# A change to a kernel

A Trainium2 kernel in raw Bass. Each change is traced through the code before it is run; then its result is given, and at the end why.

## The inputs

From the reference program:

~~~python
D_MODEL = 1024
BATCH = 1
SEQ = 256
DEPTH = 2
N_MIXERS = 2
N_RET_LAYERS = (DEPTH + 1) // 2
N_MLA_LAYERS = DEPTH // 2
MIX_WIDTH = D_MODEL
MEM_LEN = 256
MEM_HEADS = 4
MEM_HEAD_DIM = 64
MEM_WIDTH = MEM_HEADS * MEM_HEAD_DIM
TOK_WIDTH = MIX_WIDTH - MEM_WIDTH
RET_HEADS = 6
RET_DK = 128
RET_DV = TOK_WIDTH // RET_HEADS
RET_CHUNK = 128
RET_IN = 4 * TOK_WIDTH + MEM_WIDTH
MLA_HEADS = 6
MLA_NOPE = 64
MLA_ROPE = 32
MLA_DV = TOK_WIDTH // MLA_HEADS
MLA_Q_RANK = 256
MLA_KV_RANK = 128
MLA_IN = MLA_Q_RANK + MLA_KV_RANK + MLA_ROPE + MEM_WIDTH
MLA_SCALE = (MLA_NOPE + MLA_ROPE) ** -0.5
Q_BLOCK = 128
D_FF = 2816
FFN_RES_WEIGHT = 0.5
ROPE_THETA = 10000.0
NORM_EPS = 1e-6
GRID_W = 64
CTX_LEN = 256
N_EVEN = (DEPTH + 1) // 2
N_ODD = DEPTH // 2
N_MOD = 6
ML_HEADS = 4
ML_DQK = 64
ML_DV = 128
ML_CHUNK = 64
ML_CONV = 3
ML_W = ML_HEADS * ML_DV
DA_HEADS = 4
DA_DQK = 64
DA_DV = 128
DA_W = DA_HEADS * DA_DV
EVEN_IN = sum(EVEN_SIZES)
MIX_W = ML_W + DA_W
WA_HEADS = 16
def setup_inputs(seed=0):
    out = dict(first_inputs(seed))
    for name, value in second_inputs(seed + 1).items():
        if name != "x":
            out[name + "_2"] = value
    return out
def setup_inputs(seed=0):
    import zlib
    import numpy as np
    out = dict(_drawn_inputs(seed))
    spreads = {}
    factors = {'mem_norm': 6.762,
     'ret_head_norm': 3.267,
     'mla_q_norm': 5.276,
     'mla_kv_norm': 3.698,
     'mod_b_2': 4.274,
     'norm1_g_2': 8.0,
     'norm2_g_2': 8.0,
     'ev_ml_conv_b_2': 8.0,
     'ev_ml_norm_g_2': 8.0,
     'ev_da_lam_2': 5.786,
     'ev_da_norm_g_2': 8.0,
     'od_sink_2': 8.0,
     'final_g_2': 2.846}
    for name, (base, spread) in spreads.items():
        noise = np.random.default_rng([zlib.crc32(name.encode()), seed]).standard_normal(out[name].shape)
        drawn = base * np.exp(spread * noise) if base else spread * noise
        out[name] = jnp.asarray(drawn.astype(out[name].dtype))
    for name, factor in factors.items():
        out[name] = (out[name] * factor).astype(out[name].dtype)
    return out
~~~

## The kernel

This version passes the check below. Parts that the changes do not touch are left out, as marked.

~~~python
import math
from contextlib import ExitStack
import numpy as np
import concourse.bass as bass
from concourse import mybir
P = 128
D = 1024
KD = D // P
SEQ = 256
MT = SEQ // P
D_FF = 2816
FT = D_FF // P
# ... lines 13 to 66 left out
    def at(self, n):
        return self.sem, self.base + n
# ... lines 69 to 82 left out
class Core:
    def __init__(self, nc, ctx, ins):
# ... lines 85 to 87 left out
        self.ps = ctx.enter_context(nc.psum_tensor("ps", [P, 8, BANK], FP32))
        self.ident = self.sbuf("ident", [P, P])
# ... lines 90 to 97 left out
        self.orders = {n: Order(ctx.enter_context(nc.semaphore(f"{n}_order"))) for n in ("dve", "act", "pool")}
# ... lines 99 to 126 left out
def stream_weights(K, sp, use):
    end = K.taken + use + RING
    at = 0
    for first, count in K.segments:
        lo, hi = max(K.asked, at), min(end, at + count)
# ... lines 132 to 142 left out
        at += count
    K.asked = max(K.asked, min(end, at))
def load_slot(K, sp, g, row, i=0):
# ... lines 146 to 148 left out
def split_hi(K, act, n, i=0):
# ... lines 150 to 154 left out
def split_lo(K, dve, n, i=0):
    dve.wait_ge(K.sig("hi_made").sem, n + 1 + i * BODY_UNITS)
    hi, lo = K.parts(n)
    dve.tensor_tensor(lo, K.raw(n), hi.bitcast(FP32), ALU.subtract).then_inc(K.sig("unit_split").sem, 1)
def split_ahead(K, eng, split, slot, i=0):
    for m in range(2):
        split(K, eng, 2 * slot + m, i)
def wait_unit(K, pe, n, i=0):
# ... lines 163 to 168 stand in the diff
    return pe.matmul(out, w[1], x[0], start=False, stop=stop)
def split_columns(K, src, pair, quad=None):
    made = K.sig("columns_hi")
    order = K.orders["dve"]
    half = src.shape[1] // 2
    with K.block() as block:
        @block.scalar
        def _(act):
            for k in range(2):
                s = slice(k * half, (k + 1) * half)
                act.activation(pair[:, 0, s], src[:, s], ACT.Copy).then_inc(made.sem, 1)
        @block.vector
        def _(dve):
            for k in range(2):
                s = slice(k * half, (k + 1) * half)
                dve.wait_ge(*made.at(k + 1))
                last = dve.tensor_tensor(pair[:, 1, s], src[:, s], pair[:, 0, s].bitcast(FP32), ALU.subtract)
            order(dve, last)
            if quad is not None:
                add_quad(K, dve, quad)
        if quad is not None:
            @block.tensor
            def _(pe):
                multiply_quad(K, pe, quad)
            @block.gpsimd
            def _(pool):
                move_quads(K, pool, quad)
    made.past(2)
def rstd(K, dve, act, ss, width, squared, mean_done, root_done, n=1, weight=1.0):
# ... lines 198 to 207 left out
    def __init__(self, K, src, pair, gain, reserved, ctx, weight=None, row=None, quad=None):
# ... lines 209 to 220 left out
    return (K.sig(n) for n in ("squared", "mean_done", "root_done", "summed", "scaled", "turned", "high_made", "low_made"))
# ... lines 222 to 256 left out
    rstd(K, dve, None, E.sums[1], D, squared, mean_done, root_done, E.rounds)
    for t in range(MT):
        dve.tensor_scalar(E.xs[:, t, :], E.src[:, t, :], E.sums[1][:, t:t + 1], None, ALU.mult).then_inc(scaled.sem, 1)
    for k in range(KD):
        dve.wait_ge(*high_made.at(k + 1))
        dve.scalar_tensor_tensor(E.pair[:, 1, k, :], E.turned(K, k), E.gain[:, k:k + 1],
                                 E.pair[:, 0, k, :].bitcast(FP32), ALU.mult, ALU.subtract).then_inc(low_made.sem, 1)
def entry_tensor(K, pe, E):
# ... lines 265 to 270 stand in the diff
        for t in range(MT):
            if k == 0:
                pe.wait_ge(*scaled.at(t + 1))
            last = pe.transpose(E.turned(K, k)[:, t * P:(t + 1) * P], E.xs[:, t, k * P:(k + 1) * P], K.ident[:, :])
        last.then_inc(turned.sem, 1)
def entry_gpsimd(K, pool, E):
    if E.weight is not None:
        move_quads(K, pool, E.quad)
# ... lines 279 to 288 left out
        self.K, self.entry = K, entry
# ... lines 290 to 315 left out
class Modulated:
    def __init__(self, K, index, which, layer, norm, src, xs, whole, pair, banks, ready, pooled=False, behind=None):
# ... lines 318 to 325 left out
    def bank(self, K, k):
# ... lines 327 to 349 left out
def turn_tensor(K, pe, E, columns=range(KD)):
    for k in columns:
# ... lines 352 to 355 left out
        for t in range(MT):
            if k == 0:
                pe.wait_ge(*E.scaled.at(t + 1))
            last = pe.transpose(E.bank(K, k)[:, t * P:(t + 1) * P], E.xs[:, t, k * P:(k + 1) * P], K.ident[:, :])
        last.then_inc(E.turned.sem, 1)
def high_parts(K, act, E, columns):
    for k in columns:
        act.wait_ge(*E.turned.at(k + 1))
        act.activation(E.pair[:, 0, k, :], E.bank(K, k), ACT.Identity, bias=E.shift[:, k:k + 1], scale=E.gain[:, k:k + 1])\
           .then_inc(E.high_made.sem, 1)
def whole_columns(K, dve, E, columns):
    for k in columns:
# ... lines 368 to 370 left out
        dve.tensor_scalar(E.whole[:, k % E.whole.shape[1], :], E.bank(K, k), E.gain[:, k:k + 1], E.shift[:, k:k + 1],
# ... lines 372 to 377 left out
def whole_scalar(K, act, E):
    for k in range(KD):
# ... lines 380 to 382 left out
        act.activation(E.whole[:, k % E.whole.shape[1], :], E.bank(K, k), ACT.Identity, bias=E.shift[:, k:k + 1],
# ... lines 384 to 395 left out
        self.made, self.summed, self.stored = (K.sig(f"{n}{index}") for n in ("gated_made", "gated_summed", "gated_stored"))
# ... lines 397 to 412 left out
    K.residual[S.which] = K.scratch[S.which, :, :]
class EvenHead:
    def __init__(self, K, lat, ctx, y, sums, tiles, edges):
        self.K, self.lat, self.ctx, self.y, self.sums, self.tiles, self.edges = K, lat, ctx, y, sums, tiles, edges
        self.turned, self.made, self.summed = K.sig("mods_turned"), K.sig("mods_made"), K.sig("summed")
# ... lines 418 to 420 left out
        K = self.K
# ... lines 422 to 430 left out
        K = self.K
# ... lines 432 to 453 left out
        whole_columns(K, dve, self.ctx, range(4))
        prepare_vector(K, dve, self.lat)
        whole_columns(K, dve, self.ctx, range(4, KD))
        whole_columns(K, dve, self.lat, range(KD))
    def tensor(self, pe):
        K = self.K
        back = 2 * MODS * KD
        pe.wait_ge(K.sig("mods_loaded").sem, 16)
# ... lines 462 to 467 stand in the diff
    def gpsimd(self, pool):
        K = self.K
        for edge in self.edges:
            last = pool.memset(edge, 0.0)
        last.then_inc(K.sig("edges_cleared").sem, 1)
        low_parts_gpsimd(K, pool, self.ctx)
        low_parts_gpsimd(K, pool, self.lat)
        pool.wait_ge(K.sig("edges_cleared").sem, 1)
# ... lines 476 to 484 left out
        K = self.K
# ... lines 486 to 489 left out
class RouteHead:
    def __init__(self, K, E, ahead, mine, other=None):
        self.K, self.E, self.ahead, self.mine, self.other = K, E, ahead, mine, other
        self.sums = [S for S in (mine, other) if S is not None]
        self.below = self.sums[-1]
    def scalar(self, act):
        if not self.ahead:
            prepare_scalar(self.K, act, self.E)
        whole_scalar(self.K, act, self.E)
    def vector(self, dve):
        K, mine, other = self.K, self.mine, self.other
        if mine is not None:
            gate_products(K, dve, mine, range(MT))
            add_products(K, dve, mine)
        if other is not None:
            gate_products(K, dve, other, range(1))
        if not self.ahead:
            prepare_vector(K, dve, self.E)
        parts_vector(K, dve, self.E, range(4))
        if other is not None:
            gate_products(K, dve, other, range(1, MT))
        parts_vector(K, dve, self.E, range(4, KD))
# ... lines 512 to 517 stand in the diff
    def sync(self, sp):
        if self.mine is not None:
            store_sum(self.K, sp, self.mine)
    def sync_end(self, sp):
        K = self.K
        if self.other is not None:
            store_sum(K, sp, self.other)
        for S in self.sums:
# ... lines 526 to 530 left out
        for S in self.sums:
# ... lines 532 to 534 left out
        self.K, self.lat, self.ctx, self.total, self.loads = K, lat, ctx, total, loads
# ... lines 536 to 575 left out
def norm_to_columns(K, src, tiles, width, dst, gain, shift=None, quad=None):
# ... lines 577 to 583 left out
    with ExitStack() as local:
# ... lines 585 to 601 left out
        with K.block() as block:
            @block.scalar
            def _(act):
                for t in range(tiles):
                    last = act.activation(xs[:, t, :], src[:, t, :], ACT.Square, accum_out=ss[:, t:t + 1])
                last.then_inc(squared.sem, 1)
                rstd(K, None, act, ss, width, squared, mean_done, root_done)
                evacuate(act, 1)
            @block.vector
            def _(dve):
                rstd(K, dve, None, ss, width, squared, mean_done, root_done)
                for t in range(tiles):
                    dve.tensor_scalar(xs[:, t, :], src[:, t, :], ss[:, t:t + 1], None, ALU.mult)\
                       .then_inc(scaled.sem, 1)
                evacuate(dve, 0)
                if quad is not None:
                    add_quad(K, dve, quad)
            if quad is not None:
                @block.gpsimd
                def _(pool):
                    move_quads(K, pool, quad)
            @block.tensor
# ... lines 624 to 629 stand in the diff
                        pe.wait_ge(*taken[n % 2].at((n - 8) // 2 + 1))
                    for j in range(per):
                        last = pe.transpose(K.ps[:, n % 8, j * P:(j + 1) * P],
                                            xs[:, t, (k + j) * P:(k + j + 1) * P], K.ident[:, :])
                    last.then_inc(turned.sem, 1)
            @block.sync
            def _(sp):
                stream_weights(K, sp, 0)
    squared.past(1), mean_done.past(1), root_done.past(1), scaled.past(tiles), turned.past(len(groups))
    taken[0].past((len(groups) + 1) // 2), taken[1].past(len(groups) // 2)
def transposes(K, groups):
    turned = K.sig("turned")
    taken = [K.sig("turned_taken_dve"), K.sig("turned_taken_act")]
    with K.block() as block:
        @block.tensor
        def _(pe):
            for n, (sources, dst, factor) in enumerate(groups):
                if n >= 8:
                    pe.wait_ge(*taken[n % 2].at((n - 8) // 2 + 1))
                w = dst.shape[0]
                for j, s in enumerate(sources):
                    last = pe.transpose(K.ps[0:w, n % 8, j * P:(j + 1) * P], s, K.ident[:, :])
                last.then_inc(turned.sem, 1)
# ... lines 653 to 660 left out
        def _(dve):
            evacuate(dve, 0)
        @block.scalar
        def _(act):
            evacuate(act, 1)
    turned.past(len(groups))
    taken[0].past((len(groups) + 1) // 2), taken[1].past(len(groups) // 2)
def turn_columns(K, mix, columns, pair, quad):
    turned, high_made, low_made = K.sig("turned"), K.sig("high_made"), K.sig("low_made")
    with K.block() as block:
        @block.tensor
        def _(pe):
            for k in range(columns):
                for t in range(MT):
                    last = pe.transpose(K.ps[:, k, t * P:(t + 1) * P], mix[:, t, k * P:(k + 1) * P], K.ident[:, :])
                last.then_inc(turned.sem, 1)
            multiply_quad(K, pe, quad)
        @block.gpsimd
        def _(pool):
            move_quads(K, pool, quad)
        @block.scalar
        def _(act):
            for k in range(columns):
                act.wait_ge(*turned.at(k + 1))
                act.activation(pair[:, 0, k, :], K.ps[:, k, 0:SEQ], ACT.Copy).then_inc(high_made.sem, 1)
        @block.vector
        def _(dve):
            for k in range(columns):
                dve.wait_ge(*high_made.at(k + 1))
                dve.tensor_tensor(pair[:, 1, k, :], K.ps[:, k, 0:SEQ], pair[:, 0, k, :].bitcast(FP32), ALU.subtract)\
                   .then_inc(low_made.sem, 1)
            dve.wait_ge(*low_made.at(columns))
            add_quad(K, dve, quad)
# ... lines 694 to 698 left out
def project(K, columns, kt, tiles, n, out, quad=None, head=None, aside=None):
# ... lines 700 to 704 left out
    def bank(c, w):
        flat = K.ps[:, (c % sets) * banks:(c % sets + 1) * banks, :].rearrange("p b (u n) -> p (b u) n", u=2)
        return flat[:, :, 0:w]
    def evacuate(eng, which, split, between, late):
        for c in range(len(chunks) + 1):
# ... lines 710 to 718 left out
            if c >= 1 and (c - 1) % 2 == which:
                c0, w = chunks[c - 1]
                eng.wait_ge(K.sig("unit_used").sem, n0 + 2 * c)
                copy(eng, which, out[:, 0:tiles, c0:c0 + w], bank(c - 1, w)).then_inc(taken[which].sem, 1)
    with K.block() as block:
        @block.sync
        def _(sp):
            if head is not None:
                head.sync(sp)
            stream_weights(K, sp, len(chunks))
            if head is not None:
                head.sync_end(sp)
        if quad is not None:
            @block.gpsimd
            def _(pool):
                move_quads(K, pool, quad)
        if head is not None:
            @block.gpsimd
            def _(pool):
                head.gpsimd(pool)
        @block.tensor
        def _(pe):
# ... lines 741 to 744 left out
            for c, (_, w) in enumerate(chunks):
                if c >= sets:
                    pe.wait_ge(*taken[c % 2].at((c - sets) // 2 + 1))
                for t in range(tiles):
                    for k in range(kt):
# ... lines 750 to 756 left out
                        last = product3(pe, bank(c, w)[:, t, :], [columns[:, m, k, t * P:(t + 1) * P] for m in range(2)],
# ... lines 758 to 763 left out
        def _(dve):
            if head is not None:
                head.vector(dve)
            evacuate(dve, 0, split_lo, head and head.between_vector, head and head.late_vector)
            if quad is not None:
                add_quad(K, dve, quad)
        @block.scalar
        def _(act):
            if head is not None:
                head.scalar(act)
            evacuate(act, 1, split_hi, head and head.between_scalar, head and head.late_scalar)
# ... lines 775 to 787 left out
        def _(sp):
            head.sync(sp)
            stream_weights(K, sp, slots)
            head.sync_end(sp)
        @block.gpsimd
        def _(pool):
            head.gpsimd(pool)
# ... lines 795 to 813 left out
        def _(dve):
            head.vector(dve)
            for c in range(slots):
                split_ahead(K, dve, split_lo, K.taken + c + 1)
# ... lines 818 to 832 left out
def project_to_psum(K, columns, tiles, row=None, loads=()):
# ... lines 834 to 836 left out
        def _(sp):
            if row is not None:
                load_row(K, sp, row)
            for dst, src, signal in loads:
                sp.dma_start(dst, src).then_inc(signal.sem, 16)
            stream_weights(K, sp, 4)
# ... lines 843 to 857 left out
        def _(dve):
            for c in range(4):
                split_ahead(K, dve, split_lo, K.taken + c + 1)
        @block.scalar
        def _(act):
            for c in range(4):
                split_ahead(K, act, split_hi, K.taken + c + 1)
# ... lines 865 to 903 left out
    at = q * QUAD * SLOT_COLS
# ... lines 905 to 920 left out
def feed_forward(K, entry, row, ahead=None, opening=None):
# ... lines 922 to 928 left out
    with ExitStack() as local:
# ... lines 930 to 963 left out
        with K.block() as block:
            @block.sync
            def _(sp):
                if opening is not None:
                    opening.sync(sp)
                load_row(K, sp, row)
                if ahead is not None:
                    sp.dma_start(ahead.src, K.ins["ctx"].rearrange("(t p) d -> p t d", p=P)).then_inc(K.sig("ctx_loaded").sem, 16)
                stream_weights(K, sp, FFN_SLOTS)
            @block.gpsimd
            def _(pool):
                if opening is not None:
                    load_quad(K, pool, 0)
                entry_gpsimd(K, pool, entry)
                if ahead is not None:
                    load_mods(K, pool)
            @block.tensor
            def _(pe):
                if opening is not None:
                    opening.tensor(pe)
                entry_tensor(K, pe, entry)
                def step(f, i):
                    up(pe, f, i, entry if isinstance(i, int) and f == 0 else None)
                    if f:
                        down(pe, f - 1, i)
                steps(pe, step)
                down(pe, FT - 1)
            @block.scalar
            def _(act):
# ... lines 993 to 1011 left out
                if ahead is not None:
                    prepare_scalar(K, act, ahead)
            @block.vector
            def _(dve):
# ... lines 1016 to 1033 left out
                if ahead is not None:
                    prepare_vector(K, dve, ahead)
# ... lines 1036 to 1047 left out
def ffn_layer(K, layer, which, ahead=None, opening=None, **add):
    with ExitStack() as local:
# ... lines 1050 to 1052 left out
        feed_forward(K, entry, 3 * layer + 2 * which, ahead, opening)
ROT = 64 + ROPE // 2
TWO_PI = (6.28125, 0.0019350051879882812, 3.0198628878e-07)
class Opening:
    def __init__(self, K, mem, decay, ctx):
        self.K, self.mem, self.decay = K, mem, decay
# ... lines 1059 to 1069 left out
        K, ins, loaded = self.K, self.K.ins, self.loaded
# ... lines 1071 to 1080 left out
    def scalar(self, act, E):
        K, ins = self.K, self.K.ins
        squared, mean_done, root_done, summed, scaled, turned, high_made, low_made = entry_signals(K)
        act.dma_start(K.ident[:, :], ins["ident"]).then_inc(self.constants.sem, 16)
# ... lines 1085 to 1099 left out
        K = self.K
# ... lines 1101 to 1166 left out
class MemoryHead(NormHead):
# ... lines 1168 to 1171 left out
    def bank(self, k):
        return self.K.ps[:, 4 + k % 4, 0:SEQ]
    def late_tensor(self, pe, c):
        K = self.K
# ... lines 1176 to 1179 left out
        if c in (1, 2):
            for k in range(4 * c - 4, 4 * c):
                for t in range(MT):
                    last = pe.transpose(self.bank(k)[:, t * P:(t + 1) * P], self.mem[:, t, k * P:(k + 1) * P], K.ident[:, :])
                last.then_inc(self.turned.sem, 1)
    def late_scalar(self, act, c):
        if c in (1, 2):
            for k in range(4 * c - 4, 4 * c):
                act.wait_ge(*self.turned.at(k + 1))
                act.activation(self.K.wide[:, 0, k, :], self.bank(k), ACT.Copy, scale=self.gain[:, k:k + 1])\
                   .then_inc(self.high_made.sem, 1)
    def late_vector(self, dve, c):
        if c in (1, 2):
            for k in range(4 * c - 4, 4 * c):
                dve.wait_ge(*self.high_made.at(k + 1))
                dve.scalar_tensor_tensor(self.K.wide[:, 1, k, :], self.bank(k), self.gain[:, k:k + 1],
# ... lines 1196 to 1220 left out
def attend_tensor(K, pe, units, n_maps, lhs, scores_ready, scores_taken, weights_ready, turned, turned_taken,
                  out_ready, out_taken, weights, between=None):
    for step in range(len(units) + 2):
# ... lines 1224 to 1232 left out
        if 0 <= u < len(units):
# ... lines 1234 to 1236 left out
            for b in range(units[u].blocks):
                last = pe.transpose(K.ps[:, 4 + u % 2, b * P:(b + 1) * P], weights[:, u % 2, b * P:(b + 1) * P],
                                    K.ident[:, :])
# ... lines 1240 to 1251 left out
class Two:
    def __init__(self, q, k, v, first, count, t):
        self.q, self.k, self.v = q, k, v
        self.first, self.count, self.t = first, count, t
def attend_columns(K, units, pair):
    DEEP = 3
    order = K.orders["dve"]
    scored, raised, weighed, shared, turned, copied, made, rounded, taken = (K.sig(n) for n in (
        "pair_scored", "pair_raised", "pair_weighed", "pair_shared", "pair_turned", "pair_copied", "pair_made",
        "pair_rounded", "pair_taken"))
    count = len(units)
    with ExitStack() as local:
        exps = K.sbuf("exps", [P, DEEP, 2, SEQ], ctx=local)
        flipped = K.sbuf("turned_weights", [P, 2, 2, SEQ], ctx=local)
        bias = K.sbuf("bias", [P, count, 2], ctx=local)
        sums = K.sbuf("sums", [P, count, 2], ctx=local)
        def scores(i):
            return K.ps[:, i % 2 * 2:i % 2 * 2 + 2, 0:SEQ]
        def result(i, j):
            if units[i].count == 2:
                return K.ps[:, 6 + i % 2, j * P:(j + 1) * P]
            return K.ps[j * MEM_DH:(j + 1) * MEM_DH, 6 + i % 2, 0:P]
        def whole(i):
            return K.ps[:, 6 + i % 2, 0:units[i].count * P].rearrange("p (c n) -> p c n", n=P)
        def part(m, i):
            u = units[i]
            return pair[:, m, u.first:u.first + u.count, u.t * P:(u.t + 1) * P]
        with K.block() as block:
            @block.sync
            def _(sp):
                stream_weights(K, sp, 0)
            @block.tensor
            def _(pe):
                for step in range(count + 3):
                    i = step
                    if i < count:
# ... lines 1288 to 1293 left out
                    if 0 <= i < count:
# ... lines 1295 to 1297 left out
                        for j in range(2):
                            for b in range(MT):
                                last = pe.transpose(K.ps[:, 4 + i % 2, (j * MT + b) * P:(j * MT + b + 1) * P],
                                                    exps[:, i % DEEP, j, b * P:(b + 1) * P], K.ident[:, :])
# ... lines 1302 to 1313 left out
            def _(dve):
                for step in range(count + 4):
                    i = step
                    if i < count:
# ... lines 1318 to 1320 left out
                    if 0 <= i < count:
# ... lines 1322 to 1331 left out
                dve.wait_ge(*taken.at(count))
            @block.scalar
            def _(act):
                for step in range(count + 4):
                    i = step
                    if i < count:
# ... lines 1338 to 1345 left out
                    if 0 <= i < count:
# ... lines 1347 to 1352 left out
                    if 0 <= i < count:
                        act.wait_ge(*made.at(i + 1))
                        act.activation(part(0, i), whole(i), ACT.Copy).then_inc(rounded.sem, 1)
    for signal in (scored, raised, weighed, shared, turned, copied, made, rounded, taken):
        signal.past(count)
# ... lines 1358 to 1378 left out
def normalise_heads(K, y, tiles, heads, gain_row, centred, gate, gate_func, out, weight=1.0, lo=0, quad=None):
    width = heads * DV
    var_done, root_done, gated, row_loaded = (K.sig(n) for n in ("mean_done", "root_done", "gated", "row_loaded"))
    order = K.orders["dve"]
    with ExitStack() as local:
        sq = K.sbuf("sq", [P, tiles, heads, DV], ctx=local)
        row = K.sbuf("row", [P, width], ctx=local)
        with K.block() as block:
            if quad is not None:
# ... lines 1388 to 1393 stand in the diff
            @block.sync
            def _(sp):
                sp.dma_start(row[:, :], broadcast_rows(gain_row, width)).then_inc(row_loaded.sem, 16)
            @block.vector
            def _(dve):
                for t in range(tiles):
                    mu = K.stat[:, 8 * t:8 * t + heads]
# ... lines 1401 to 1424 left out
            def _(act):
                if gate is not None:
                    act.activation(gate, gate, gate_func).then_inc(gated.sem, 1)
                act.wait_ge(*var_done.at(1))
                for t in range(tiles):
                    var = K.stat[:, 32 + 7 * t:32 + 7 * t + heads]
                    last = act.activation(var, var, ACT.Sqrt)
                last.then_inc(root_done.sem, 1)
# ... lines 1433 to 1435 left out
def retention(K, rows, decay, mix):
# ... lines 1437 to 1439 left out
    lag_loaded = K.sig("lag_loaded")
    with ExitStack() as local:
        q = K.sbuf("ret_q", [P, HEADS, SEQ], ctx=local)
        k = K.sbuf("ret_k", [P, HEADS, SEQ], ctx=local)
        with ExitStack() as inner:
            tmp = K.sbuf("rot_tmp", [P, 4, TOK // 2], ctx=inner)
            quad = next_quad(K)
            with K.block() as block:
# ... lines 1448 to 1453 stand in the diff
                @block.vector
                def _(dve):
                    rotate(K, dve, q4, 64, K.sin[:, :, 0:64], K.cos[:, :, 0:64], tmp)
                    rotate(K, dve, k4, 64, K.sin[:, :, 0:64], K.cos[:, :, 0:64], tmp)
                    order(dve, dve.tensor_scalar(k4, k4, DV ** -0.5, None, ALU.mult))
                    add_quad(K, dve, quad)
        transposes(K, [([x4[:, t, h, :] for t in range(MT)], dst[:, h, :].rearrange("p (t n) -> p t n", n=P), None)
                       for x4, dst in ((q4, q), (k4, k)) for h in range(HEADS)])
# ... lines 1462 to 1471 left out
            def _(sp):
                sp.dma_start(lag[:, :, :, :], K.ins["lag"]).then_inc(lag_loaded.sem, 16)
            @block.gpsimd
            def _(pool):
                move_quads(K, pool, quad)
# ... lines 1477 to 1538 left out
def mla(K, rows, qm, mkv, columns):
    order = K.orders["dve"]
    with ExitStack() as local:
        qr = K.sbuf("mla_qr", [P, MT, HEADS * MLA_DQ], ctx=local)
        kv = K.sbuf("mla_kv", [P, MT, HEADS * (NOPE + DV)], ctx=local)
        kr = K.sbuf("mla_kr", [P, MT, HEADS, MLA_DQ], ctx=local)
        with ExitStack() as inner:
            latent = K.sbuf("latent", [P, 4, SEQ], ctx=inner)
            pair = K.sbuf("latent_pair", [P, 2, 4, SEQ], FP32R, ctx=inner)
            cq, ckv = latent[:, 0:2, :], latent[:, 2:3, :]
# ... lines 1549 to 1554 stand in the diff
            split_columns(K, latent, pair)
            project(K, pair[:, :, 0:2, :], 2, MT, HEADS * MLA_DQ, qr, quad=next_quad(K))
            project(K, pair[:, :, 2:3, :], 1, MT, HEADS * (NOPE + DV), kv)
        tmp = K.sbuf("rot_tmp", [P, 4, HEADS * ROPE // 2], ctx=local)
        q4 = qr[:, :, :].rearrange("p t (h d) -> p t h d", h=HEADS)
        kv4 = kv[:, :, :].rearrange("p t (h d) -> p t h d", h=HEADS)
        krot = rows[:, :, Q_RANK + KV_RANK:Q_RANK + KV_RANK + ROPE].unsqueeze(2)
        quad = next_quad(K)
        with K.block() as block:
            @block.tensor
            def _(pe):
                multiply_quad(K, pe, quad)
            @block.gpsimd
            def _(pool):
                move_quads(K, pool, quad)
            @block.vector
            def _(dve):
                sin, cos = K.sin[:, :, 64:ROT], K.cos[:, :, 64:ROT]
                rotate(K, dve, q4[:, :, :, NOPE:MLA_DQ], ROPE // 2, sin, cos, tmp)
                rotate(K, dve, krot, ROPE // 2, sin, cos, tmp)
                for t in range(MT):
                    dve.tensor_copy(kr[:, t, :, 0:NOPE], kv4[:, t, :, 0:NOPE])
                    last = dve.tensor_copy(kr[:, t, :, NOPE:MLA_DQ], krot[:, t, :, :].broadcast_to([P, HEADS, ROPE]))
                order(dve, last)
                add_quad(K, dve, quad)
# ... lines 1580 to 1592 left out
def first_block(K):
    ins = K.ins
    with ExitStack() as local:
        mem_pair = K.wide
        K.sin = K.sbuf("sin", [P, MT, ROT], ctx=local)
        K.cos = K.sbuf("cos", [P, MT, ROT], ctx=local)
        decay = K.sbuf("decay", [P, 2 * HEADS], ctx=local)
        K.x = K.sbuf("x", [P, MT, D], ctx=local)
        K.mix = K.sbuf("mix", [P, MT, D], ctx=local)
        K.quad_ring = K.over("quad_ring", [P, QUAD, SLOT], K.both_at)
        K.mod_tiles = K.sbuf("mod_tiles", [2 * MODS * KD, 2, P], ctx=local)
        K.quad_bias = K.sbuf("quad_bias", [P, 2, SLOT_COLS], ctx=local)
        K.quad_rows = K.sbuf("quad_rows", [P, 2, SLOT_COLS], ctx=local)
        K.conditions = K.sbuf("conditions", [P, KD, P // QUAD // 2, 2], ctx=local)
        K.rows = K.sbuf("gain_rows", [P, 2, D], ctx=local)
        K.row_order = [ins["norm_gains"][layer, n, :] for layer in range(2) for n in (1, 3, 5)]
# ... lines 1609 to 1642 left out
        with ExitStack() as inner:
# ... lines 1644 to 1648 left out
            ffn_layer(K, 1, 1, ahead=ctx, weight=1.0, row=4, quad=next_quad(K))
# ... lines 1650 to 1656 left out
    K.residual = [K.scratch[0, :, :], ins["ctx"]]
# ... lines 1658 to 1666 left out
    at = (layer * MODS + mod) * D
# ... lines 1668 to 1670 left out
def gates_and_values(K, pair, padded, qk, vo, decay, total, mask):
# ... lines 1672 to 1679 left out
    ready, made = K.sig("logs_made"), K.sig("a_made")
# ... lines 1681 to 1685 left out
    with ExitStack() as local:
# ... lines 1687 to 1697 left out
        with K.block() as block:
            @block.sync
            def _(sp):
                sp.dma_start(tri[:, :, :], ins["tri"]).then_inc(tri_loaded.sem, 16)
                sp.dma_start(bias[:, :], broadcast_rows(ins["gate_b"], EV_GATES)).then_inc(tri_loaded.sem, 16)
                sp.wait_ge(*convolved.at(1))
                sp.dma_start(mask[:, :, :, :], ins["ml_mask"]).then_inc(K.sig("ml_mask_loaded").sem, 16)
                stream_weights(K, sp, slots)
            @block.tensor
            def _(pe):
# ... lines 1708 to 1716 left out
                def spread_two(first):
                    pe.wait_ge(*made.at(2))
                    for n in (first, first + 1):
                        if n >= 2:
                            pe.wait_ge(*taken[n % 2].at(n // 2))
                        for t in range(TILES):
                            last = pe.matmul(K.ps[:, 4 + n % 2, t * P:(t + 1) * P],
                                             a[:, t, n // ML_HEADS, n % ML_HEADS].unsqueeze(1).broadcast_to([P, P]),
                                             K.ident[:, :], start=True, stop=True)
# ... lines 1726 to 1853 left out
        K.turned_weights = K.sbuf("turned_weights", [P, 2, 512], ctx=local)
# ... lines 1855 to 1902 left out
            def _(sp):
                sp.dma_start(row[:, :], broadcast_rows(K.ins["ml_norm_g"], width)).then_inc(row_loaded.sem, 16)
                sp.dma_start(lp[:, :, :].rearrange("p a n -> p (a n)"), broadcast_rows(K.ins["da_lam"], 256))\
                  .then_inc(lam_loaded.sem, 16)
                stream_weights(K, sp, slots)
            @block.gpsimd
            def _(pool):
                for n in range(2, 2 * slots + 2):
                    split_lo(K, pool, n0 + n)
                pool.wait_ge(K.sig("unit_split").sem, n0 + 2 * slots + 2)
# ... lines 1913 to 2058 left out
def turned_heads(K, rows, mix, q, k):
    turned, rounded = K.sig("turned"), K.sig("columns_hi")
    taken = [K.sig("turned_taken_dve"), K.sig("turned_taken_act")]
    pair = K.both
    sources = [[mix[:, t, c * P:(c + 1) * P] for t in range(TILES)] for c in range(4)]
    for at in (0, 512):
        sources += [[rows[:, t, at + h * P:at + (h + 1) * P] for t in range(TILES)] for h in range(4)]
    by_vector = [0, 1, 2, 3, 4, 6, 8, 10]
    by_scalar = [5, 7, 9, 11]
    def bank(n):
        return K.ps[:, n % 8, :]
# ... lines 2070 to 2075 stand in the diff
                    pe.wait_ge(*taken[which is by_scalar].at(which.index(n - 8) + 1))
                for j, src in enumerate(group):
                    last = pe.transpose(K.ps[:, n % 8, j * P:(j + 1) * P], src, K.ident[:, :])
                last.then_inc(turned.sem, 1)
        @block.vector
        def _(dve):
            for n in by_vector:
                dve.wait_ge(*turned.at(n + 1))
                if n < 4:
                    dve.wait_ge(*rounded.at(n + 1))
                    last = dve.tensor_tensor(pair[:, 1, n, :], bank(n), pair[:, 0, n, :].bitcast(FP32), ALU.subtract)
                elif n < 8:
                    last = dve.tensor_scalar(q[:, n - 4, :], bank(n), MEM_DH ** -0.5, None, ALU.mult)
                else:
                    last = dve.tensor_copy(k[:, n - 8, :], bank(n))
                last.then_inc(taken[0].sem, 1)
        @block.scalar
        def _(act):
            for n in (0, 1, 2, 3, 5, 7, 9, 11):
                act.wait_ge(*turned.at(n + 1))
                if n < 4:
                    act.activation(pair[:, 0, n, :], bank(n), ACT.Copy).then_inc(rounded.sem, 1)
                elif n < 8:
                    act.activation(q[:, n - 4, :], bank(n), ACT.Copy, scale=MEM_DH ** -0.5).then_inc(taken[1].sem, 1)
                else:
                    act.activation(k[:, n - 8, :], bank(n), ACT.Copy).then_inc(taken[1].sem, 1)
    turned.past(len(sources)), rounded.past(4), taken[0].past(8), taken[1].past(4)
def difference_attention(K, rows, mix, lam):
# ... lines 2104 to 2109 left out
    scored, raised, exped, shared, turned, copied, made, taken = (K.sig(n) for n in (
        "pair_scored", "pair_raised", "pair_weighed", "pair_shared", "pair_turned", "pair_copied", "pair_made",
        "pair_taken"))
# ... lines 2113 to 2115 left out
    with ExitStack() as local:
# ... lines 2117 to 2133 left out
        with K.block() as block:
            @block.sync
            def _(sp):
                sp.dma_start(row[:, :], broadcast_rows(K.ins["da_norm_g"], heads * DV)).then_inc(row_loaded.sem, 16)
                stream_weights(K, sp, 0)
            @block.tensor
            def _(pe):
                for step in range(len(work) + 3):
# ... lines 2142 to 2151 left out
                    if 0 <= i < len(work):
# ... lines 2153 to 2155 left out
                        for b in range(keys(i) // P):
                            last = pe.transpose(K.ps[:, 4 + i % 2, b * P:(b + 1) * P], exps[:, i % DEEP, 0, b * P:(b + 1) * P],
                                                K.ident[:, :])
                        last.then_inc(turned.sem, 1)
                    i = step - 3
                    if i >= 0:
                        h, t = work[i]
                        pe.wait_ge(*copied.at(i + 1))
                        if i >= 2:
                            pe.wait_ge(*taken.at(i - 1))
                        blocks = keys(i) // P
                        for b in range(blocks):
# ... lines 2168 to 2173 stand in the diff
                        last = pe.transpose(K.ps[:, h, t * P:(t + 1) * P], out[:, h, t, :], K.ident[:, :])
                    last.then_inc(columns.sem, 1)
            @block.vector
            def _(dve):
                for step in range(len(work) + 5):
                    i = step
                    if i < len(work):
# ... lines 2181 to 2246 left out
def window_attention(K, pair, sin, cos, mask, head, spare):
# ... lines 2248 to 2253 left out
    with ExitStack() as local:
# ... lines 2255 to 2261 left out
            rotate(K, dve, qrows[:, :, :].rearrange("p t (h d) -> p t h d", d=WA_DH), 32, sin, cos, tmp)
        project(K, pair, KD, TILES, 2 * kv_width, kv, aside=rotate_queries)
        doubled = K.sig("keys_doubled")
        with K.block() as block:
            @block.sync
            def _(sp):
                sp.dma_start(sink[:, :], broadcast_rows(ins["sink"], WA_HEADS)).then_inc(loaded.sem, 16)
# ... lines 2269 to 2274 stand in the diff
                for t in range(MT, TILES):
                    for n in range(2):
                        last = dve.tensor_copy(k2[:, t, :, n, :], heads_of(t))
                order(dve, last)
            @block.scalar
            def _(act):
                for t in range(MT):
                    for n in range(2):
                        last = act.activation(k2[:, t, :, n, :], heads_of(t), ACT.Copy)
                last.then_inc(doubled.sem, 1)
                act.wait_ge(*doubled.at(1))
# ... lines 2286 to 2294 left out
def attend_window(K, q, k, v, mask, sink, pair, spare):
    PAIRS = 3
    order = K.orders["dve"]
    scored, raised, weighed, shared, turned, copied, made, rounded, taken = (K.sig(n) for n in (
        "pair_scored", "pair_raised", "pair_weighed", "pair_shared", "pair_turned", "pair_copied", "pair_made",
        "pair_rounded", "pair_taken"))
# ... lines 2301 to 2303 left out
    with ExitStack() as local:
# ... lines 2305 to 2313 left out
        with K.block() as block:
            @block.sync
            def _(sp):
                stream_weights(K, sp, 0)
            @block.tensor
            def _(pe):
                for step in range(len(work) + 3):
# ... lines 2321 to 2330 left out
                    if 0 <= i < len(work):
# ... lines 2332 to 2334 left out
                        for j in range(2):
                            for b in range(TILES):
                                last = pe.transpose(K.ps[:, 4 + j, b * P:(b + 1) * P], rows[:, i % PAIRS, j, b * P:(b + 1) * P],
                                                    K.ident[:, :])
# ... lines 2339 to 2406 left out
def rank_groups(K, dve, groups, first_done=None):
# ... lines 2408 to 2432 left out
def route(K, pair, routes, keys_dram, hit_whole, head, lent=None):
# ... lines 2434 to 2446 left out
    with ExitStack() as local:
# ... lines 2448 to 2466 left out
        ident = K.sbuf("peer_ident", [P, P], BF16, ctx=local)
        numbers = K.sbuf("peer_numbers", [P, MT, 2, TOPK, CH], BF16, ctx=local)
        hit = hit_whole.bitcast(BF16).rearrange("p t n -> p (t n)").rearrange("p (t r a c) -> p t r a c", t=MT, r=2, a=TOPK)
        with K.block() as block:
            @block.sync
            def _(sp):
                sp.dma_start(keys[:, :, :].rearrange("p h k -> p (h k)"), keys_dram).then_inc(loaded.sem, 16)
                head.sync(sp)
                stream_weights(K, sp, PEER_HEADS + AHEAD // 2)
                head.sync_end(sp)
            @block.gpsimd
            def _(pool):
                pool.iota(iota[:, :], [[1, TOPK]], base=0, channel_multiplier=0, allow_small_or_imprecise_dtypes=True)\
                    .then_inc(tables_made.sem, 1)
                for n in range(2, first_u + AHEAD + 1):
                    split_lo(K, pool, n0 + n)
                pool.wait_ge(K.sig("unit_split").sem, n0 + first_u + AHEAD + 1)
            @block.tensor
            def _(pe):
# ... lines 2486 to 2529 left out
                for t in range(MT):
                    pe.transpose(K.ps[:, t, 0:P], gates[:, t, :], K.ident[:, :])
                for t in range(MT):
                    for r in range(2):
                        pe.wait_ge(*found.at(2 * t + r + 1))
                        for n in range(TOPK):
                            last = pe.matmul(K.ps[:, t, (1 + r) * P:(2 + r) * P], hit[:, t, r, n, :], ident[:, :],
# ... lines 2537 to 2539 left out
            def _(act):
# ... lines 2541 to 2553 left out
                for step in range(PEER_HEADS + 1):
# ... lines 2555 to 2568 left out
                    if step == 2:
                        act.wait_ge(*tables_made.at(1))
                        act.activation(ident[:, :], K.ident[:, :], ACT.Copy)
# ... lines 2572 to 2679 left out
def spread_routes(K, routes, G):
# ... lines 2681 to 2686 left out
    with ExitStack() as inner:
# ... lines 2688 to 2694 left out
        def bank(n):
            return K.ps[:, n // 2 % BANKS, (n % 2) * GROUP * KEYS:(n % 2 + 1) * GROUP * KEYS]
        with K.block() as block:
            @block.gpsimd
            def _(pool):
                pool.iota(hits[:, 0, 0, 0, :], [[1, KEYS]], base=0, channel_multiplier=0,
                          allow_small_or_imprecise_dtypes=True).then_inc(iota_made.sem, 1)
                for n in range(groups):
                    if not to_act(n):
                        pool.wait_ge(*compared.at(n + 1))
                        rows = hits[:, n % BUFFERS, 0, :, :]
                        gates = routes[:, 0, n * GROUP:(n + 1) * GROUP].unsqueeze(2).broadcast_to([P, GROUP, KEYS])
                        pool.tensor_tensor(rows, rows, gates, ALU.mult).then_inc(by_pool.sem, 1)
# ... lines 2708 to 2721 left out
            def _(pe):
                for n in range(groups):
                    pe.wait_ge(*gated(n))
                    if n >= 2 * BANKS and n % 2 == 0:
                        pe.wait_ge(*stored.at(n // 2 - BANKS + 1))
                    for m in range(GROUP):
                        last = pe.matmul(bank(n)[:, m * KEYS:(m + 1) * KEYS], hits[:, n % BUFFERS, 1, m, :],
                                         hits[:, n % BUFFERS, 0, m, :], start=True, stop=True)
                    last.then_inc(spread.sem, 1)
# ... lines 2731 to 2763 left out
def experts(K, pair, G, loads, ahead=None):
# ... lines 2765 to 2771 left out
    following = K.taken + KEYS < sum(count for _, count in K.segments)
    early = ahead_activations(K, K.taken)
    early_weighted = K.sig("early_activations_weighted")
    with ExitStack() as local:
# ... lines 2776 to 2779 left out
        def count(signal, e, i=0):
# ... lines 2781 to 2808 left out
        with K.block() as block:
            @block.sync
            def _(sp):
                sp.wait_ge(*early_weighted.at(1))
                stream_weights(K, sp, KEYS - 12)
                sp.wait_ge(weights_made.sem, weights_made.base + STEPS * 4 * FRONT)
                for dst, src, signal in loads:
                    sp.dma_start(dst, src).then_inc(signal.sem, 16)
                stream_weights(K, sp, KEYS)
            @block.tensor
            def _(pe):
                def step(e, i):
                    activations(pe, e, i)
                    outputs(pe, e - 1, i)
                activations(pe, AHEAD)
                for e in range(AHEAD):
                    outputs(pe, e)
                steps(pe, step)
                outputs(pe, KEYS - 1)
            @block.scalar
            def _(act):
# ... lines 2830 to 2832 left out
                def gelu(e, i=0):
                    act.wait_ge(*count(summed, e, i))
# ... lines 2835 to 2854 left out
                if ahead is not None:
                    prepare_scalar(K, act, ahead)
            @block.vector
            def _(dve):
                def add_halves(e, i=0):
                    dve.wait_ge(unit_used, n0 + u_unit(e) + 1 + i * BODY_UNITS)
                    dve.wait_ge(*count(lows_copied, e, i))
                    dve.tensor_tensor(gelued[:, e % 2, :], lows[:, e % 2, :], K.ps[:, 4 + e % 2, 0:SEQ], ALU.add)\
                       .then_inc(summed.sem, 1)
                def weigh(e, i=0):
                    dve.wait_ge(*count(gelu_done, e, i))
# ... lines 2866 to 2901 left out
                if ahead is not None:
                    prepare_vector(K, dve, ahead)
# ... lines 2904 to 2914 left out
        def _(act):
            act.activation(K.stat[:, 59:60], K.stat[:, 59:60], ACT.Sqrt)
            for t in range(MT):
                act.wait_ge(*total.summed.at(t + 1))
                last = act.activation(total.y[:, t, :], x[:, t, :], ACT.Square, accum_out=ss[:, t:t + 1])
            last.then_inc(squared.sem, 1)
            rstd(K, None, act, ss, D, squared, mean_done, root_done)
        @block.vector
        def _(dve):
            gate_products(K, dve, total, range(MT))
            add_products(K, dve, total)
            rstd(K, dve, None, ss, D, squared, mean_done, root_done)
            dve.wait_ge(K.sig("final_loaded").sem, 16)
            for t in range(MT):
                dve.scalar_tensor_tensor(x[:, t, :], x[:, t, :], ss[:, t:t + 1], gain, ALU.mult, ALU.mult)\
                   .then_inc(scaled.sem, 1)
        @block.sync
        def _(sp):
            for t in range(MT):
                sp.wait_ge(*scaled.at(t + 1))
                sp.dma_start(K.out[t * P:(t + 1) * P, :], x[:, t, :]).then_inc(stored.sem, 16)
            sp.wait_ge(*stored.at(32))
# ... lines 2937 to 2943 left out
def spread_and_experts(K, layer, loads, ahead):
    with ExitStack() as local:
        G, at = K.placed("G", [P, KEYS, SEQ], ctx=local)
# ... lines 2947 to 2949 left out
        experts(K, K.wide, G, loads(front), ahead(front))
# ... lines 2951 to 2966 left out
        project_to_psum(K, K.both, TILES, loads=loads)
# ... lines 2968 to 3026 left out
        project_to_psum(K, pair, MT, loads=[(row, gate_row(K, 1, 2, 0), row_sig[0])])
# ... lines 3028 to 3062 left out
        K = Core(nc, ctx, ins)
        K.segments = segments()
        K.scratch = nc.dram_tensor("residuals_dram", (2, SEQ, D), FP32, kind="Internal").ap()
        K.mod_scratch = nc.dram_tensor("mod_rows_dram", (2, 2 * MODS * D), FP32, kind="Internal").ap()
        K.out = out
        K.mods = K.sbuf("mods", [P, 2, 2, MODS * KD])
        K.scales = K.sbuf("scales", [P, 2, 2, 2, KD])
        K.wide, K.wide_at = K.placed("wide", [P, 2, KD, SEQ], FP32R)
        K.routes = K.sbuf("routes", [P, 3, SEQ])
        K.kept = ctx.enter_context(ExitStack())
        K.axial = K.sbuf("axial", [P, 2, MT, 32], ctx=K.kept)
        K.both, K.both_at = K.placed("both_pair", [P, 2, KD, 2 * SEQ], FP32R, K.kept)
# ... lines 3075 to 3116 left out
def kernel(**inputs):
# ... lines 3118 to 3142 left out
    arrays = {
        "x": a["x"][0], "mem": a["mem"][0], "positions": np.ascontiguousarray(a["positions"].reshape(MT, P).T).astype(np.int32),
        "norm_gains": a["norm_gains"], "ret_head_norm": a["ret_head_norm"].reshape(-1),
        "ret_log_decay": a["ret_log_decay"].reshape(-1), "cols": cols, "ident": np.eye(P, dtype=np.float32),
# ... lines 3147 to 3162 left out
~~~

## The check

Each version is built for the chip and then run in the instruction-level simulator with its race detector on. The run must end, and the outputs must be finite and agree with the reference within bounds. A version can fail by a data race, a semaphore race, a deadlock, NaN or inf, wrong values, a read of memory that it has not written, or a refusal by the build. The simulator fills memory that was never written with NaN and refuses most reads of bytes that still belong to an earlier tile. The race detector takes semaphore waits and drains, with what follows from them, as order. Queue order serves between TensorE's matmuls and transposes, except in the row-tile case below; on another engine it does not order a compute instruction's write after an earlier compute instruction's read, whatever the distance. It also counts as data races, when nothing orders them, two engines on one PSUM bank and 32-partition quadrant, reads included; two matmuls from different row tiles of one tiling mode into one bank and quadrant; and two Pool instructions in which different Q7 cores both read or both write the same 16 partitions, the cores being counted from each operand's start partition. A wait on an engine's compute instruction covers its earlier compute instructions. Most reads of SBUF or PSUM bytes last written under another tensor's name are refused, padding included.

## Change 1, to the kernel above

~~~diff
--- before.py
+++ after.py
@@ -163,6 +163,9 @@
     pe.wait_ge(K.sig("unit_split").sem, n + 1 + i * BODY_UNITS)
 def used(K, instruction):
     instruction.then_inc(K.sig("unit_used").sem, 1)
+def keep_awake(K, pe, bank, count):
+    for _ in range(count):
+        pe.transpose(K.ps[:, bank, 0:P], K.ident[:, :], K.ident[:, :])
 def product3(pe, out, w, x, start, stop):
     pe.matmul(out, w[0], x[0], start=start, stop=False)
     pe.matmul(out, w[0], x[1], start=False, stop=False)
@@ -265,6 +268,7 @@
     squared, mean_done, root_done, summed, scaled, turned, high_made, low_made = entry_signals(K)
     if E.weight is not None:
         multiply_quad(K, pe, E.quad)
+        keep_awake(K, pe, 5, 28)
     for k in range(KD):
         if k >= 7:
             pe.wait_ge(*low_made.at(k - 6))
@@ -462,6 +466,7 @@
         for w in range(2):
             last = pe.transpose(K.ps[:, 6, w * P:w * P + back], self.tiles[:, w, :], K.ident[0:back, 0:back])
         last.then_inc(self.turned.sem, 1)
+        keep_awake(K, pe, 7, 42)
         pe.wait_ge(*self.made.at(1))
         turn_tensor(K, pe, self.ctx)
         turn_tensor(K, pe, self.lat)
@@ -512,6 +517,8 @@
         if other is not None:
             add_products(K, dve, other)
     def tensor(self, pe):
+        if not self.ahead:
+            keep_awake(self.K, pe, 7, 60)
         turn_tensor(self.K, pe, self.E)
     def wait_banks(self, pe, t):
         pe.wait_ge(*self.below.made.at(t + 1))
@@ -624,6 +631,7 @@
             def _(pe):
                 if quad is not None:
                     multiply_quad(K, pe, quad)
+                keep_awake(K, pe, 7, 16)
                 for n, (t, k) in enumerate(groups):
                     pe.wait_ge(*scaled.at(t + 1))
                     if n >= 8:
@@ -1388,6 +1396,7 @@
                 @block.tensor
                 def _(pe):
                     multiply_quad(K, pe, quad)
+                    keep_awake(K, pe, 5, 75)
                 @block.gpsimd
                 def _(pool):
                     move_quads(K, pool, quad)
@@ -1448,6 +1457,7 @@
                 @block.tensor
                 def _(pe):
                     multiply_quad(K, pe, quad)
+                    keep_awake(K, pe, 5, 80)
                 @block.gpsimd
                 def _(pool):
                     move_quads(K, pool, quad)
@@ -1549,6 +1559,9 @@
             norm_to_columns(K, rows[:, :, 0:Q_RANK], MT, Q_RANK, cq, K.cols[:, C_QN:C_QN + 2], quad=next_quad(K))
             norm_to_columns(K, rows[:, :, Q_RANK:Q_RANK + KV_RANK], MT, KV_RANK, ckv, K.cols[:, C_KVN:C_KVN + 1])
             with K.block() as block:
+                @block.tensor
+                def _(pe):
+                    keep_awake(K, pe, 7, 12)
                 @block.vector
                 def _(dve):
                     order(dve, dve.memset(latent[:, 3:4, :], 0.0))
@@ -2070,6 +2083,7 @@
     with K.block() as block:
         @block.tensor
         def _(pe):
+            keep_awake(K, pe, 7, 34)
             for n, group in enumerate(sources):
                 if n >= 8:
                     which = by_vector if n - 8 in by_vector else by_scalar
@@ -2168,6 +2182,7 @@
                             last = pe.matmul(result(i), flipped[:, i % 2, b * P:(b + 1) * P],
                                              rows[:, b, 1024 + h * DV:1024 + (h + 1) * DV], start=(b == 0), stop=(b == blocks - 1))
                         last.then_inc(made.sem, 1)
+                keep_awake(K, pe, 5, 24)
                 for h in range(heads):
                     pe.wait_ge(*weighed.at(h + 1))
                     for t in range(TILES):
@@ -2269,6 +2284,9 @@
                 sp.wait_ge(*loaded.at(16))
             def heads_of(t):
                 return kv[:, t, 0:kv_width].rearrange("p (h d) -> p h d", d=WA_DH)
+            @block.tensor
+            def _(pe):
+                keep_awake(K, pe, 7, 48)
             @block.vector
             def _(dve):
                 rotate(K, dve, kv[:, MT:TILES, 0:kv_width].rearrange("p t (h d) -> p t h d", d=WA_DH), 32, sin, cos, tmp)
~~~

### Trace

1. Hunks, in order.
- `keep_awake`: `count` PE transposes of `K.ident` into `K.ps[:, bank, 0:P]`, all 128 partitions, with no wait and no increment.
- `entry_tensor`: bank 5, 28 times, after `multiply_quad`.
- `EvenHead.tensor`: bank 7, 42 times, after the bank 6 transposes.
- `RouteHead.tensor`: bank 7, 60 times, when `not self.ahead`, before `turn_tensor`.
- `norm_to_columns`: bank 7, 16 times, after an optional `multiply_quad`.
- `normalise_heads` and `retention`: bank 5, 75 and 80 times, after `multiply_quad`.
- `mla`: bank 7, 12 times, new tensor body.
- `turned_heads`: bank 7, 34 times.
- `difference_attention`: bank 5, 24 times, between the loop and the column transposes.
- `window_attention`: bank 7, 48 times, new tensor body.

2. Legality of the instruction. The destination is 128 fp32 columns, 512 bytes, inside one 2 KiB bank. The operands are fp32 SBUF [128,128]; the same form is used by `pe.transpose(..., K.ident[:, :])` elsewhere. The data written is the identity, finite. `K.ident` comes from `act.dma_start(K.ident[:, :], ins["ident"])` in the opening. The first entry runs beside that DMA, but the new call there is under `E.weight is not None`, and the wait inside `opening.tensor` is left out. Whether the first entry has a weight is not printed; a first layer has no earlier sum to add.

3. A transpose changes bits as well as data. The PSUM page of the Trainium skill says that a TensorE write with its first flag clears written-bits over the whole 2 KiB bank for the quadrants written. So each call must find columns 0:128 of its bank free of live results and the bank free of open accumulation groups, and no other engine may touch that bank meanwhile.

4. `entry_tensor`, bank 5. Is the previous sublayer's output there? Four banks hold 2 tiles of 1024 fp32, and the experts use banks 4 and 5 for activations (`K.ps[:, 4 + e % 2, 0:SEQ]`), so outputs of that kind sit outside bank 5. In the entry, `if k >= 7: pe.wait_ge(*low_made.at(k - 6))` shows seven banks in rotation for the turned columns. PE writes of bank 5 for a later k follow on the PE queue. The output banks of the FFN are not printed, so bank 5 there stays plausible rather than closed.

5. `EvenHead`, bank 7. The preceding two transposes go to `K.ps[:, 6, w * P:w * P + back]`, bank 6 only. The new ones go to bank 7 before `pe.wait_ge(self.made.at(1))`. A reader of bank 6 is in another bank, so no collision there. Whether `self.sums` are read out of bank 7 is in lines left out; expert outputs for one stream fill only four banks.

6. `RouteHead`. The question is who reads bank 7 when this head starts. The vector body begins:
`if mine is not None: gate_products(K, dve, mine, range(MT))`, then `if other is not None: gate_products(K, dve, other, range(1))`, and after four columns `gate_products(K, dve, other, range(1, MT))`.
These take projected sums still in PSUM: `wait_banks` makes the PE wait on `self.below.made.at(t + 1)` before reusing them, with `below` the last sum.

7. Size of those sums. `project_to_psum(K, K.both, TILES, loads=loads)` leaves tiles of latent and context together. `K.both` is `[P, 2, KD, 2 * SEQ]`, 512 rows, so TILES is 4. Four tiles of 1024 fp32 are 4 × 4096 bytes per partition, 16 KiB, which is all eight 2 KiB banks. Whatever the order of tiles, bank 7 belongs to one of the two sums when both exist.

8. Is `ahead` true in that case, skipping the call? With `mine` present the head first adds the products and only afterwards runs `if not self.ahead: prepare_vector(K, dve, self.E)`, where the normalisation starts from the new residual. `project_to_psum`, as printed, has no preparation of a next norm, unlike `experts`, whose `if ahead is not None: prepare_vector(K, dve, ahead)` serves the later head. So the head that follows the two-stream projection has `ahead` false, and the call runs. The constructor call itself is left out.

9. Order. `keep_awake(self.K, pe, 7, 60)` is the first PE work of this head's tensor body. No wait in the added lines relates it to `gated_made`; the waits that `turn_tensor` performs (`E.scaled`, and the left-out ones) come after it. DVE reads bank 7 in `gate_products`, either at once or, for the second tile of `other`, only after four parts columns. So PE writes all four quadrants of bank 7 with nothing between it and the DVE reads. That is a bank conflict and a write over live data: columns 0:128 would become identity. The 60 short transposes finish well before the late read, so values would also be wrong.

10. `norm_to_columns`, bank 7, with `quad=next_quad(K)` from `mla`. Where does the quad result lie? The banks of `multiply_quad` are left out, but the entry rotates seven banks beside a quad, which leaves one; the other calls after a `multiply_quad` use bank 5. If the quad is in bank 7 and covers columns 0:128, `add_quad`, last in the vector body, reads identity columns. DVE's `evacuate(dve, 0)` waits on `turned`, raised by a PE instruction after the 16, and a wait covers earlier ones, so this would be damage to values rather than a race. It rests on unseen lines and stays a second suspicion.

11. `normalise_heads` and `retention`, bank 5: the printed vector work there is on SBUF, and the earlier block's banks are done at its end as far as shown. Nothing printed reads bank 5.

12. `mla` and `window_attention` tensor bodies: beside them run a memset, rotations and copies of SBUF tiles; no PSUM operand is printed there. `turned_heads`: bank 7 is first filled by group 7 later on the same PE queue; readers wait `turned.at(8)`, which covers the 34.

13. `difference_attention`, bank 5: readers of banks 4 and 5 are the copies of turned weights. The last trip has `pe.wait_ge(*copied.at(i + 1))` with i the last unit, so every copy is complete before the 24 begin. Results and column banks `K.ps[:, h, ...]`, h up to 3, lie elsewhere. Closed.

14. Weighing. The strongest fault is step 9: unwaited PE writes to bank 7 while the two-stream sums fill all banks and DVE is still reading them. The race detector would flag this before any comparison of outputs. The possible quad overwrite of step 10 would show only as values at the end. The forecast is a data race, with doubt because the head's construction and bank assignment are not printed.

Verdict before the run: it fails with a data race (chance of passing: 23 in 100).

### Result

The version failed with a data race.

~~~text
PsumBankConflict: PSUM bank conflict (core 0): DVE READ(ps) and the earlier PE WRITE(ps) both use PSUM bank 7, partitions 0-31, and nothing orders them: the earlier instruction is PE instruction #9827 and engine DVE is only synchronized with PE instructions through #9809.
Prior Instruction I-13800 :  PE Matmult out=[dt.float32@ps_set+3584:[[4096, 128], [1, 128]]] in=[dt.float32@ident_50_set:[[128, 128], [1, 128]], dt.float32@ident_50_set:[[128, 128], [1, 128]]] start_tensor_calc=True stop_tensor_calc=True is_transpose=True tile_size=(128, 128) tile_position=(0, 0) 
Current Instruction I-14760 : DVE TensorTensor out=[dt.float32@gated_13189_set+1024:[[4096, 128], [1, 1024]]] in=[dt.float32@ps_set+3072:[[4096, 128], [1, 1024]], dt.float32@gate_row0_13186_set:[[1024, 128], [1, 1024]]] op=AluOpType.mult  update:S[gated_made0]++1
~~~

## Trying a fix

Step 9 found it: the bank 7 write at ps+3584 is RouteHead's keep_awake, and the DVE read at ps+3072, updating gated_made0, is mine's second tile. DVE knows PE only through #9809, before #9827. Step 10's likely quad overwrite moves to bank 5 as well.

~~~diff
--- before.py
+++ after.py
@@ -519,4 +519,6 @@
     def tensor(self, pe):
         if not self.ahead:
+            if self.mine is not None:
+                pe.wait_ge(*self.mine.made.at(MT))
             keep_awake(self.K, pe, 7, 60)
         turn_tensor(self.K, pe, self.E)
@@ -632,5 +634,5 @@
                 if quad is not None:
                     multiply_quad(K, pe, quad)
-                keep_awake(K, pe, 7, 16)
+                keep_awake(K, pe, 5, 16)
                 for n, (t, k) in enumerate(groups):
                     pe.wait_ge(*scaled.at(t + 1))
~~~

Both products of mine precede its second increment, so the 60 transposes follow the bank 7 read. That wait needs no turned column; a wait for other's second tile would deadlock behind parts_vector(range(4)). Bank 5 matches the other printed calls after multiply_quad. The risks are left-out bank assignments, a head with other alone whose tile lies in bank 7, or a later fault that the first one hid. Chance of passing: 80 in 100.

The patched version passed the check.

The run confirms that the wait on `mine.made.at(MT)` can be met and orders the bank 7 access; the patched version was not run on a chip. It cures the fault and keeps all 60 transposes, giving up their overlap with the products of `mine`. A head without `mine` still has no wait, and no printed line shows one. The move to bank 5 guessed at left-out lines and was not tested alone.

## Why change 1 failed

The check's rule on two engines in one PSUM bank and quadrant decides the case: an order is needed, whichever columns each touches. Before the change, the first PE work of this head was `turn_tensor`, whose waits, partly left out, likely kept PE off a bank still being read. The added call stands ahead of them.

A chip could be harmed too. The PSUM page of the Trainium skill gives a collision error with wrong data for overlapping accesses. Transposes that land before the read would also leave identity in the live sum's columns.

The trace in hindsight. Steps 6 and 9 decided it: the printed head reads the sums on DVE while the new PE call has no wait.

Step 9 rests its wrong values on the wrong read in "finish well before the late read". That late read is the second tile of `other`. The sum in bank 7 is `mine`: in the patched version a wait on `mine.made` alone passes, and it could not order PE against a later tile of `other`.

Steps 2, 4, 5, 7 and 8 lean on left-out lines for placement or construction; the result settles that the call runs with a sum in bank 7. Whether four tiles or only two stood in PSUM there is not shown. Step 10's quad overwrite stays a guess: no run tried it alone, and the patched version writes bank 5 in `norm_to_columns`, so its pass does not say whether bank 7 would have failed.

To carry over. When filler PE writes are put at the head of a block, check which PSUM banks still hold the previous block's results, and whether waits order the first filler write after every read of the bank that it writes.
